# A change to a kernel

A Trainium2 kernel in raw Bass. Each change is traced through the code before it is run; then its result is given, and at the end why.

## The inputs

From the reference program:

~~~python
D_MODEL = 1024
BATCH = 1
SEQ = 256
DEPTH = 1
HEAD_DIM = 64
SWA_HEADS = 4
SWA_KV_HEADS = 2
SWA_WINDOW = 128
SWA_BLOCK = 128
MOBA_HEADS = 4
MOBA_BLOCK = 256
MOBA_TOPK = 3
MOBA_QCHUNK = 64
DN_HEADS = 4
DN_HEAD_DIM = 128
DN_CONV = 4
DN_CHUNK = 64
D_FF = 2816
FFN_CONV = 3
NORM_EPS = 1e-6
NEG_INF = -1e30
SWA_Q = SWA_HEADS * HEAD_DIM
SWA_KV = SWA_KV_HEADS * HEAD_DIM
MOBA_W = MOBA_HEADS * HEAD_DIM
DN_W = DN_HEADS * DN_HEAD_DIM
MIX_WIDTH = SWA_Q + MOBA_W + DN_W
IN_SPLIT_SIZES = (SWA_Q, SWA_KV, SWA_KV, MOBA_W, MOBA_W, MOBA_W, 3 * DN_W, DN_W, DN_HEADS, DN_HEADS)
IN_WIDTH = SWA_Q + 2 * SWA_KV + 3 * MOBA_W + 4 * DN_W + 2 * DN_HEADS
N_META = 16
CHUNK = 128
PAD = CHUNK - N_META
CONF_WIDTH = D_MODEL
CONF_KERNEL = 31
SSM_INNER = 2 * D_MODEL
SSM_HEAD_DIM = 64
SSM_HEADS = SSM_INNER // SSM_HEAD_DIM
SSM_GROUPS = 4
SSM_STATE = 128
SSM_CONV = 7
XBC_WIDTH = SSM_INNER + 2 * SSM_GROUPS * SSM_STATE
N_BRANCHES = 2
N_EXPERTS = 16
CAPACITY_FACTOR = 2
def setup_inputs(seed=0):
    out = dict(first_inputs(seed))
    for name, value in second_inputs(seed + 1).items():
        if name != "x":
            out[name + "_2"] = value
    return out
def setup_inputs(seed=0):
    import zlib
    import numpy as np
    out = dict(_drawn_inputs(seed))
    spreads = {}
    factors = {'ffn_conv_b': 2.843,
     'w_norm_mix_2': 4.709,
     'b_conf_dw_2': 5.786,
     'conf_ln_g_2': 8.0,
     'conf_ln_b_2': 8.0,
     'b_ssm_conv_2': 5.005,
     'ssm_d_2': 8.0,
     'w_ssm_norm_2': 6.922,
     'w_norm_ffn_2': 6.382,
     'w_norm_final_2': 2.951}
    for name, (base, spread) in spreads.items():
        noise = np.random.default_rng([zlib.crc32(name.encode()), seed]).standard_normal(out[name].shape)
        drawn = base * np.exp(spread * noise) if base else spread * noise
        out[name] = __import__('jax').numpy.asarray(drawn.astype(out[name].dtype))
    for name, factor in factors.items():
        out[name] = (out[name] * factor).astype(out[name].dtype)
    return out
~~~

## The kernel

This version passes the check below. Parts that the changes do not touch are left out, as marked.

~~~python
from contextlib import ExitStack
import concourse.bass as bass
from concourse import mybir
F32 = mybir.dt.float32
ALU = mybir.AluOpType
ACT = mybir.ActivationFunctionType
AX = mybir.AxisListType.X
P = 128
S = 256
META = 16
T = META + S
D = 1024
DC = D // P
# ... lines 14 to 17 left out
NH = 8
# ... lines 19 to 21 left out
SH = 32
SG = 4
# ... lines 24 to 29 left out
TOK = [(0, META), (META, P), (META + P, P)]
# ... lines 31 to 37 left out
_n = 0
for _name, _rows in PAR_ROWS:
# ... lines 40 to 46 stand in the diff
    PANELS[_name] = _n
    _n += _count
PANELS_N = _n
# ... lines 50 to 62 stand in the diff
             "aff_turned": ("PX_done", 12), "c0_ready": ("rn_sum", 4), "cb_done": ("bB_done", 2),
             "centred": ("ba_copied", 1), "conf_conv": ("ba_ready", 1), "conf_ready": ("bd_ready", 2),
             "conv6": ("conv_ready", 1), "csig_ready": ("expG_read", 1), "dt_copied": ("gate_w", 1),
             "dt_done": ("ba_done", 1), "dt_exp": ("exps_ready", 2), "dt_ln": ("ez_ready", 1),
             "dt_neg": ("heads_copied", 2), "dt_w": ("kb_ready", 2), "dta_ready": ("mixed_ready", 1),
# ... lines 68 to 72 left out
             "lg_copied": ("scores_read", 2), "lg_done": ("heads_done", 2), "lg_exp": ("raw1_ready", 1),
             "lg_shifted": ("shifted", 2), "ln_ready": ("silu_ready", 2), "m_ready": ("BT_ready", 14),
# ... lines 75 to 86 stand in the diff
        after = {name: count for name, (_, count) in CONTINUES.items()}
        def ev(name):
            name = CONTINUES[name][0] if name in CONTINUES else name
            if name not in events:
                events[name] = ctx.enter_context(nc.semaphore(name))
            return events[name]
        arena = ctx.enter_context(nc.sbuf_tensor("arena", [P, 53000], F32))
# ... lines 94 to 107 left out
        G = [psum[:, 4 + b, :] for b in range(4)]
        hT = cut(DC, T)
        ident, m_gt, m_lt = cut(P), cut(P), cut(P)
        m_le, one_row, m_ge = cut(P), cut(META + P), cut(P)
        ones = one_row[:, 0:P]
        mask_f = arena[:, top[0] - 3 * P - META:top[0] - P - META]
        mask_b = arena[:, top[0] - 2 * P - META:top[0]]
        par = cut(PAR_N)
        esmall = cut(64)
# ... lines 117 to 124 stand in the diff
        def pcol(name, i=0):
            return par[:, PAR[name] + i:PAR[name] + i + 1]
        def pdyn(name, i):
            return par[:, bass.ds(i + PAR[name], 1)]
        uT = cut(DC, T)
# ... lines 130 to 141 left out
        bias = cut(NH, S)
# ... lines 143 to 187 left out
        cc = cut(DC, T)
        raw_cf = cut(16, T)
        gts = raw_cf
        zT = cut(16, T)
        xraw = [cut(6, T + 6) for _ in range(2)]
        gq = [cut(6, T) for _ in range(2)]
# ... lines 194 to 196 left out
        m_f2 = cut(8, P)
        m_b2 = cut(8, T)
# ... lines 199 to 203 left out
        mask_f0, mask_b0, d16 = cut(T), cut(META), cut(META)
# ... lines 205 to 208 left out
        dts = cut(3, 2 * SH)
        rrow = cut(T)
        rep16 = cut(8, META)
        ssum = cut(T)
        assert top[0] <= 53000
# ... lines 214 to 225 stand in the diff
        six = sq.rearrange("p a b -> p (a b)")[:, 0:6 * T].rearrange("p (a b) -> p a b", a=6)
        scr = nc.dram_tensor("scr", [4, 2, 8, T], F32).ap()
# ... lines 228 to 389 left out
        def _(pe):
# ... lines 391 to 422 left out
            def sum_parts(bank, src, chunks, width):
                for c in range(chunks):
                    ins = mm(bank[:, 0:width], ones, src[:, c, 0:width], start=c == 0, stop=c == chunks - 1)
                return ins
# ... lines 427 to 444 left out
            for qb in range(2):
# ... lines 446 to 463 left out
                nt = NH * (qb + 1)
# ... lines 465 to 555 left out
            pe.wait_ge(ev("u_copied"), 1)
# ... lines 557 to 559 left out
            ins.then_inc(ev("st1_done"), 1)
# ... lines 561 to 564 left out
            pe.wait_ge(ev("st1_copied"), 1)
            pe.wait_ge(ev("wT_copied"), 1)
# ... lines 567 to 577 left out
            for b in range(2):
                mm(use(2 + b, "ro_ln", b + 1), ones, sq_dn[:, b * 512:(b + 1) * 512],
                   start=True, stop=True).then_inc(ev("ro_sum"), 1)
            pe.wait_ge(ev("mixed_ready"), 1)
            dense_panels(4, lambda c: mixed[:, c, :], S)
            for norm in range(2):
                pe.wait_ge(ev("sq_ready"), 4 + norm)
                sum_parts(use(norm, "rs_ready", 2 + norm), sq, DC, S).then_inc(ev("sum_ready"), 1)
# ... lines 586 to 603 left out
            sum_parts(use(2, "rs_ready", 4), sq, DC, S).then_inc(ev("sum_ready"), 1)
            pe.wait_ge(ev("sq_ready"), 7)
            sum_parts(use(0, "rs_ready", 5), sq, DC, T).then_inc(ev("sum_ready"), 1)
# ... lines 607 to 616 stand in the diff
                pe.wait_ge(slot_loaded[k], 16 * (m + 1))
                pe.wait_ge(copied[k], m)
# ... lines 619 to 624 left out
            def mid_panels(kinds):
                for kind, _ in kinds:
                    if kind == "out":
                        pe.wait_ge(ev("conf_ready"), after["conf_ready"] + 1)
# ... lines 629 to 656 stand in the diff
                    mm(bank[:, 0:T], flat(sel[:, 8 * g:8 * g + 8, :]), rrow[0:64, :], start=True, stop=True)
                    mm(bank[:, T:T + n0], flat(sel[:, 32 + 8 * g:40 + 8 * g, :]), rrow[0:64, 0:n0], start=True,
                       stop=True).then_inc(ev("meta_done"), 1)
            def ssm_turn(g):
                q = gq[g % 2]
                pe.wait_ge(ev("g6_ready"), after["g6_ready"] + g + 1)
                if g == 0:
                    pe.wait_ge(ev("w0_ready"), after["w0_ready"] + SG)
                for ck, at in ((0, L1), (1, L2)):
                    for b in range(4):
                        ins = nc.tensor.transpose(G[ck][:, b * P:(b + 1) * P], q[:, b, at], ident)
                    ins.then_inc(ev("xt_done"), 1)
                pe.wait_ge(ev("x0_ready"), after["x0_ready"] + g + 1)
                for b in range(4):
                    ins = mm(G[2][:, b * P:(b + 1) * P], x0rep[:, b, :], ident, start=True, stop=True)
                ins.then_inc(ev("xt_done"), 1)
            def ssm_cb(g):
                q = gq[g % 2]
                for ck, lhs in enumerate((q[:, 4, L1], q[:, 4, L2], x0rep[:, 4, :])):
                    pe.wait_ge(ev("x_ready"), after["x_ready"] + 3 * g + ck + 1)
                    ins = mm(G[ck][:, 0:T], lhs, q[:, 5, :], start=True, stop=True)
                ins.then_inc(ev("cb_done"), 1)
            def ssm_y(g):
                pe.wait_ge(ev("m_ready"), after["m_ready"] + g + 1)
                for b in range(4):
# ... lines 682 to 688 left out
                    mm(bank[:, 0:n0], xb[:, 0, b * P:(b + 1) * P], m_b0, start=False, stop=False, skip_group_check=True)
                    ins = mm(bank[:, 0:T], xf[:, 0, b * P:(b + 1) * P], m_f0, start=False, stop=True, skip_group_check=True)
# ... lines 691 to 697 stand in the diff
                into = pair[(base + g) % 2]
                pe.wait_ge(slot_loaded[k], 16 * (n[0] // 2 + 1))
                if j == 0:
                    pe.wait_ge(copied[(base + g) % 2], (base + g) // 2 + (g // 2))
                pe.wait_ge(ev("yn_ready"), 2 * j + 2)
                for b in range(2):
                    for c in range(DC):
                        ins = mm(into[:, b, 0:T], slot8[k][:, c, b * P:(b + 1) * P], zT[:, 8 * j + c, :],
# ... lines 706 to 719 stand in the diff
                    pe.wait_ge(ev("conf_conv"), after["conf_conv"] + 1)
# ... lines 721 to 728 stand in the diff
                    mid_panels(MID_B[g][0:2])
                    if g == 1:
# ... lines 731 to 738 stand in the diff
                    ssm_sum(3)
            for i in range(5, 8):
                out_half(i)
# ... lines 742 to 760 left out
            for q in range(6):
                ck, half = q // 2, q % 2
                t0, nt = TOK[ck]
# ... lines 764 to 784 left out
            def gather(x):
                for c in range(DC):
                    bank = G[2 * (c % 2)]
                    at = x * DC + c
                    if at >= 2:
                        pe.wait_ge(ev("xg_ready"), after["xg_ready"] + at - 1)
# ... lines 791 to 853 left out
        def _(act):
# ... lines 855 to 875 left out
            def sigmoid_ln(tmp, x, name):
                A(tmp, x, ACT.Abs)
                act.drain()
                A(tmp, tmp, ACT.Exp, scale=-1.0)
                act.drain()
                A(tmp, tmp, ACT.Ln, bias=ones[0:tmp.shape[0], 0:1]).then_inc(ev(name + "_ln"), 1)
# ... lines 882 to 945 left out
            for ck, dst in ((0, vn0), (1, vn1)):
                act.wait_ge(ev("u_done"), ck + 1)
                A(dst.rearrange("p a b -> p (a b)"), G[ck], ACT.Copy).then_inc(ev("u_copied"), 1)
            act.wait_ge(ev("wT_done"), 1)
            A(wT.rearrange("p a b -> p (a b)"), G[2], ACT.Copy).then_inc(ev("wT_copied"), 1)
            act.wait_ge(ev("st1_done"), 1)
            A(st1.rearrange("p a b -> p (a b)"), G[3], ACT.Copy).then_inc(ev("st1_copied"), 1)
            for ck in range(2):
# ... lines 954 to 956 left out
                A(oT[:, :, ck * P:(ck + 1) * P], G[ck].rearrange("p (a b) -> p a b", a=4), ACT.Copy).then_inc(ev("o_copied"), 1)
            act.drain()
            A(sq_dn[:, 0:1024], oT.rearrange("p a b -> p (a b)"), ACT.Square).then_inc(ev("sq_ready"), 1)
# ... lines 960 to 962 left out
            for b in range(2):
                act.wait_ge(ev("ro_sum"), b + 1)
                A(ro[:, b * 512:(b + 1) * 512], G[2 + b], ACT.Ln, scale=1.0 / P, bias=eps_t).then_inc(ev("ro_ln"), 1)
            act.drain()
            A(ro, ro, ACT.Exp, scale=-0.5).then_inc(ev("ro_ready"), 1)
# ... lines 968 to 970 left out
            A(sq[:, :, 0:S], mT, ACT.Square).then_inc(ev("sq_ready"), 1)
            norm_scale(2, 0, S)
            act.wait_ge(ev("res_ready"), 1)
            A(sq[:, :, 0:S], hT[:, :, META:T], ACT.Square).then_inc(ev("sq_ready"), 1)
            norm_scale(3, 1, S)
            base = n[0]
            with act.Fori(0, 11) as i:
                for j in range(2):
                    k, m = (base + j) % 2, (base + j) // 2
                    act.wait_ge(panel_done[k], i + (m + 1))
                    A(raw_ff[:, bass.ds(i * 2 + FB * j, 2), 2:2 + S], pair[k][:, :, 0:S], ACT.Copy).then_inc(copied[k], 1)
# ... lines 982 to 985 left out
            with act.Fori(0, 4) as i:
# ... lines 987 to 992 left out
                A(fT[:, bass.ds(i * 2, 2), :], pair[base % 2][:, :, 0:S], ACT.Copy).then_inc(copied[(base + 1) % 2], 1)
            n[0] += 8
            act.drain()
            A(sq[:, :, 0:S], fT, ACT.Square).then_inc(ev("sq_ready"), 1)
            norm_scale(4, 2, S)
            act.wait_ge(ev("h1_ready"), 1)
# ... lines 999 to 1005 stand in the diff
                act.wait_ge(panel_done[k], m + 1)
                A(d, pair[k][:, :, 0:T], ACT.Copy).then_inc(copied[k], 1)
                n[0] += 1
            def copy_mid(kinds):
                for kind, j in kinds:
                    if kind == "xbc":
                        g, b = j // 3, 2 * (j % 3)
                        copy_panel(xraw[g % 2][:, b:b + 2, 3:3 + T])
                    else:
                        copy_panel({"conf": raw_cf, "z": zT, "gate": gts, "out": bcf}[kind][:, 2 * j:2 * j + 2, :])
            def first_taps(g):
                act.drain()
                for b, blk in enumerate((4 * g, 4 * g + 1, 4 * g + 2, 4 * g + 3, g + 16, g + 20)):
                    ins = A(gq[g % 2][:, b, :], xraw[g % 2][:, b, 0:T], ACT.Identity, scale=pcol("ssm_w", blk),
                            bias=pcol("ssm_b", blk))
                ins.then_inc(ev("tap_ready"), 1)
# ... lines 1022 to 1028 left out
            def arg_exp(tmp, name, count, done):
                act.wait_ge(ev(name + "_arg"), count)
                A(tmp, tmp, ACT.Exp).then_inc(ev(done), 1)
            def load_rows(g):
                act.dma_start(flat(rbc.rearrange("p a b c -> p a (b c)")),
                              scr[g].rearrange("(o a) b c -> o (a b c)", o=1).to_broadcast([P, 2 * 8 * T])).then_inc(ev("rbc_loaded"), 16)
            def cross_decays(g):
                act.wait_ge(ev("g6_ready"), after["g6_ready"] + g + 1)
                A(x0rep.rearrange("p b (r s) -> p b r s", r=8),
                  gq[g % 2][:, 0:5, 0:META].unsqueeze(2).to_broadcast([P, 5, 8, META]), ACT.Copy).then_inc(ev("x0_ready"), 1)
# ... lines 1039 to 1043 left out
                for h in range(8):
                    A(m_b2[:, h, 0:META + P], rbc[:, 1, h, 0:META + P], ACT.Exp,
                      bias=nct[:, 1, 32 + 8 * g + h:33 + 8 * g + h])
            def own_decays(g):
# ... lines 1048 to 1051 left out
                A(m_f2, m_f2, ACT.Exp).then_inc(ev("w_done"), 1)
                if g < 3:
                    act.wait_ge(ev("w_done"), after["w_done"] + g + 1)
                    load_rows(g + 1)
            def z_ln(g):
# ... lines 1057 to 1086 stand in the diff
                A(w0[:, g, 0:META], w0[:, g, 0:META], ACT.Exp).then_inc(ev("w0_ready"), 1)
# ... lines 1088 to 1099 stand in the diff
                if g == 3:
                    z_ln(3)
                own_decays(g)
                if g == 3:
                    sigmoid_ln(gate_t, gts[:, 0:DC, :], "gates")
                    act.wait_ge(ev("z_arg"), 4)
                    A(zt_last, zt_last, ACT.Exp).then_inc(ev("z_exp"), 1)
                    act.wait_ge(ev("gates_arg"), 1)
                    A(gts[:, 0:DC, :], gate_t, ACT.Exp).then_inc(ev("gsig_ready"), 1)
# ... lines 1109 to 1111 left out
                else:
# ... lines 1113 to 1119 left out
                    act.wait_ge(ev("y_done"), after["y_done"] + 4 * g + 4)
                    z_ln(g)
                    if g == 1:
                        act.wait_ge(ev("centred"), after["centred"] + 1)
                        A(conf_t, cc, ACT.Square).then_inc(ev("sq_ready"), 1)
# ... lines 1125 to 1131 left out
                    act.wait_ge(ev("conv6"), after["conv6"] + g + 2)
# ... lines 1133 to 1136 left out
                    if g == 1:
                        act.wait_ge(ev("conf_scaled"), 1)
                        for c in range(DC):
                            A(cc[:, c, :], cc[:, c, :], ACT.Identity, bias=pcol("ln_b", c))
                        act.drain()
                    arg_exp(six, "group", g + 2, "sig6")
                    if g == 1:
                        sigmoid_ln(conf_t, cc, "conf")
# ... lines 1145 to 1153 stand in the diff
            act.wait_ge(ev("ssum_ready"), 1)
            A(rs[:, 0:T], ssum, ACT.Ln, scale=1.0 / (2 * D), bias=eps_t)
            act.drain()
            A(rs[:, 0:T], rs[:, 0:T], ACT.Exp, scale=-0.5).then_inc(ev("rs_ready"), 1)
            for i in range(4):
                act.wait_ge(ev("hpart_ready"), i + 1)
                A(sq[:, 2 * i:2 * i + 2, :], hT[:, 2 * i:2 * i + 2, :], ACT.Square).then_inc(ev("hsq_ready"), 1)
            norm_scale(7, 1, T)
            act.dma_start(wfin, a["w_norm_final_2"].rearrange("(a n) -> a n", a=1).to_broadcast([P, D])).then_inc(ev("wfin_loaded"), 16)
            act.wait_ge(ev("hn_turned"), after["hn_turned"] + 2)
            for q in range(6):
                nt = TOK[q // 2][1]
                act.wait_ge(ev("hn_turned"), after["hn_turned"] + q + 1)
                A(hn_tok[0:nt, q // 2, (q % 2) * 512:(q % 2 + 1) * 512], G[2 + q % 2][0:nt, :], ACT.Copy).then_inc(ev("hn_tok_copied"), 1)
                if q == 1:
                    act.wait_ge(ev("lg_shifted"), after["lg_shifted"] + 1)
                    A(lg, lg, ACT.Exp).then_inc(ev("lg_exp"), 1)
            def copy_gathered(x):
                for c in range(DC):
                    act.wait_ge(ev("gathered"), after["gathered"] + x * DC + c + 1)
                    A(xg[:, c, x * HALF:(x + 1) * HALF], G[2 * (c % 2)][:, 0:HALF], ACT.Copy).then_inc(ev("xg_ready"), 1)
            copy_gathered(0)
            def expert(e, first=False):
# ... lines 1177 to 1184 left out
                A(otT[0:CAP, :], G[1][0:CAP, 0:S], ACT.Copy).then_inc(ev("ot_copied"), 1)
                for x in range(2):
                    act.wait_ge(ev("h_turned"), e * 2 + x + 1)
                    A(hx[:, 8 * x:8 * x + 8, :].rearrange("p a b -> p (a b)"), G[3 - 2 * x][:, 0:8 * CAP],
                      ACT.Copy).then_inc(ev("hx_copied"), 1)
# ... lines 1190 to 1203 left out
            A(ss[:, 0:2], ss[:, 0:2], ACT.Exp, scale=-0.5).then_inc(ev("rfin_ready"), 1)
        @block.vector
        def _(dve):
            v = nc.vector
            TS, TT, STT, CP = v.tensor_scalar, v.tensor_tensor, v.scalar_tensor_tensor, v.tensor_copy
            MUL, ADD, SUB, MAX = ALU.mult, ALU.add, ALU.subtract, ALU.max
            def sigmoid_arg(tmp, x, name, count=1):
                dve.wait_ge(ev(name + "_ln"), count)
                STT(tmp, x, 0.0, tmp, ALU.min, SUB).then_inc(ev(name + "_arg"), 1)
# ... lines 1213 to 1355 left out
            for lv in range(7):
                for ck in range(2):
# ... lines 1358 to 1363 left out
                    TT(XT[ck], XT[ck], g3(2 * ck + 1), SUB).then_inc(ev("XT_ready"), 1)
                dve.drain()
            dve.wait_ge(ev("u_copied"), 2)
            dve.wait_ge(ev("ws_done"), 1)
            TT(vn1, vn1, G[2].rearrange("p (a b) -> p a b", a=4), SUB).then_inc(ev("vn1_ready"), 1)
# ... lines 1369 to 1372 left out
            dve.wait_ge(ev("ro_ready"), 1)
# ... lines 1374 to 1381 left out
            residual(mT, "mix_post", META, S).then_inc(ev("res_ready"), 1)
            dve.wait_ge(ev("rs_ready"), 3)
            dve.drain()
            normed(lambda c: uT[:, c, 0:S], lambda c: hT[:, c, META:T], "ffn_pre", S).then_inc(ev("u_ready"), 1)
# ... lines 1386 to 1414 left out
            residual(fT, "ffn_post", META, S).then_inc(ev("h1_ready"), 1)
            dve.wait_ge(ev("rs_ready"), 5)
# ... lines 1417 to 1452 stand in the diff
            def conv6(g, taps):
                for tap in taps:
                    for b, blk in enumerate((4 * g, 4 * g + 1, 4 * g + 2, 4 * g + 3, g + 16, g + 20)):
                        STT(gq[g % 2][:, b, :], xraw[g % 2][:, b, tap:tap + T], pcol("ssm_w", blk + 24 * tap),
                            gq[g % 2][:, b, :], MUL, ADD)
# ... lines 1458 to 1464 left out
            def glu(x):
                return raw_cf[:, 8 * x:8 * x + 8, :].rearrange("p (c h) t -> p c h t", h=2)
            def glu_mul(x):
                dve.wait_ge(ev("glu_exp"), after["glu_exp"] + x + 1)
                TT(cpad[:, 4 * x:4 * x + 4, 15:15 + T], glu(x)[:, :, 0, :], glu_t, MUL).then_inc(ev("cpad_ready"), 1)
            def silu(g):
                dve.wait_ge(ev("sig6"), after["sig6"] + g + 1)
# ... lines 1472 to 1485 stand in the diff
                    TT(t16[:, 0, :], bank[:, 0:n0], d16, MUL)
                    TT(t16[:, 1, :], bank[:, T:T + n0], d16, MUL)
                    dve.drain()
                    v.tensor_reduce(c0[:, 2 * g:2 * g + 2], t16, AX, ADD)
# ... lines 1490 to 1493 left out
                    STT(w0[:, g, 0:n0], bank[:, 0:n0], c0[:, 2 * g:2 * g + 1], tb0, SUB, ALU.min).then_inc(ev("c0_ready"), 1)
                    dve.drain()
            def scaled(dst, bank, ck, off):
                wt = dts[:, ck, off:off + 8].unsqueeze(2).to_broadcast([P, 8, 64])
                return TT(dst[:, ck, :].rearrange("p (h c) -> p h c", h=8), bank.rearrange("p (h c) -> p h c", h=8), wt, MUL)
# ... lines 1499 to 1510 stand in the diff
                    scaled(xb, G[at], ck, 32 + 8 * g).then_inc(ev("x_ready"), 1)
                dve.wait_ge(ev("cb_done"), after["cb_done"] + g + 1)
                TT(cb_f1, G[0][:, n0:T], mask_f, MUL)
                TT(cb_b1, G[0][:, 0:n0 + P], mask_b[:, P:], MUL)
                TT(cb_f2, G[1][:, L2], m_le, MUL)
# ... lines 1516 to 1522 stand in the diff
                TT(m_f2, rbc[:, 0, :, L2], col(1, 0, P), SUB)
                TT(m_b2[:, :, L2], rbc[:, 1, :, L2], col(1, 32, P), SUB)
                dve.drain()
                TT(m_f1[:, :, 0:P], m_f1[:, :, 0:P], m_b1[:, :, n0:n0 + P], ALU.min).then_inc(ev("e_ready"), 1)
                TT(m_f2, m_f2, m_b2[:, :, L2], ALU.min).then_inc(ev("e_ready"), 1)
            def ssm_m(g):
                TT(m_f0, w0[:, g, :], cb_f0, MUL)
                TT(m_b0, w0[:, g, 0:n0], cb_b0, MUL)
                dve.wait_ge(ev("w_done"), after["w_done"] + g + 1)
# ... lines 1532 to 1540 left out
            def ssm_out(g):
                for b in range(4):
                    dve.wait_ge(ev("y_done"), after["y_done"] + 4 * g + b + 1)
                    STT(gq[g % 2][:, b, :], gq[g % 2][:, b, :], d_col[:, 4 * g + b:4 * g + b + 1], G[b][:, 0:T], MUL,
                        ADD).then_inc(ev("y_read"), 1)
            def z_silu(g, tmp):
                zg = zT[:, 4 * g:4 * g + 4, :]
                dve.wait_ge(ev("z_exp"), after["z_exp"] + g + 1)
                TT(zg, zg, tmp, MUL)
            def gated(g):
                zg = zT[:, 4 * g:4 * g + 4, :]
                dve.drain()
                TT(zg, zg, gq[g % 2][:, 0:4, :], MUL).then_inc(ev("yz_ready"), 1)
            dve.wait_ge(ev("pads_ready"), after["pads_ready"] + 1)
            dve.wait_ge(ev("tap_ready"), after["tap_ready"] + 1)
# ... lines 1556 to 1564 stand in the diff
                if g < 2:
                    conf_taps(g)
# ... lines 1567 to 1577 left out
                if g == 1:
                    dve.wait_ge(ev("mean_done"), after["mean_done"] + 1)
                    TS(rs[:, 0:T], G[3][:, 0:T], 1.0 / D, None, MUL).then_inc(ev("mean_read"), 1)
                    dve.drain()
                    TT(cc, cc, rs[:, 0:T].unsqueeze(1).to_broadcast([P, DC, T]), SUB).then_inc(ev("centred"), 1)
                dve.wait_ge(ev("tap_ready"), after["tap_ready"] + g + 2)
# ... lines 1584 to 1587 left out
                dve.nop().then_inc(ev("conv6"), 1)
# ... lines 1589 to 1592 left out
                if g == 1:
                    dve.wait_ge(ev("rs_ready"), 6)
                    dve.drain()
                    normed(lambda c: cc[:, c, :], lambda c: cc[:, c, :], "ln_g", T).then_inc(ev("conf_scaled"), 1)
# ... lines 1597 to 1600 left out
                if g == 1:
                    sigmoid_arg(conf_t, cc, "conf")
                    dve.wait_ge(ev("csig_ready"), after["csig_ready"] + 1)
                    TT(cc, cc, conf_t, MUL).then_inc(ev("conf_ready"), 1)
# ... lines 1605 to 1607 left out
            dve.wait_ge(ev("ssum_done"), after["ssum_done"] + SG)
            TT(ssum, ssum, G[3][:, 0:T], ADD).then_inc(ev("ssum_ready"), 1)
# ... lines 1610 to 1691 left out
            with dve.Fori(0, E) as e:
# ... lines 1693 to 1703 left out
                dve.wait_ge(ev("scattered"), after["scattered"] + e + 1)
                TT(hacc.rearrange("p a b -> p (a b)"), hacc.rearrange("p a b -> p (a b)"),
                   psum[:, 0:4, :].rearrange("p a b -> p (a b)"), ADD).then_inc(ev("acc_done"), 1)
# ... lines 1707 to 1713 left out
def blocks_of(w, first, last):
    import numpy as np
    w = np.asarray(w)[:, first:last]
    rows, cols = w.shape
    v = w.reshape(rows // P, P, cols // PW, PW).transpose(2, 1, 0, 3)
    return v.reshape(cols // PW, P, (rows // P) * PW)
def laid_out(inputs):
# ... lines 1721 to 1723 left out
    w2 = f["w_in_2"][0]
# ... lines 1725 to 1727 left out
    xbc = [block(4096 + P * b) for g in range(SG) for b in (4 * g, 4 * g + 1, 4 * g + 2, 4 * g + 3, 16 + g, 20 + g)]
    conf = [block(h * D + P * c) for c in range(DC) for h in range(2)]
# ... lines 1730 to 1736 left out
        np.stack([middle[kind][j] for kind, j in MID]),
        np.stack([out_parts[h][g] for g, h in SSM_OUT]), blocks_of(f["w_out_2"][0], 0, D)])
# ... lines 1739 to 1748 left out
    par = np.concatenate([f[src[name]].reshape(rows, P) for name, rows in PAR_ROWS]).T
    by_part = lambda w: w.reshape(DC, P, w.shape[1]).transpose(1, 0, 2).reshape(P, DC * w.shape[1])
    rows = lambda v: np.broadcast_to(v.reshape(1, -1), (P, v.size))
# ... lines 1752 to 1759 stand in the diff
            "experts": np.concatenate([gate_up, down], 1), "par_cols": par, "early_cols": early,
            "late_cols": late, "x_cols": x_cols, "w_norm_final_2": f["w_norm_final_2"]}
def kernel(**inputs):
    import numpy as np
# ... lines 1764 to 1775 left out
~~~

## The check

Each version is built for the chip and then run in the instruction-level simulator with its race detector on. The run must end, and the outputs must be finite and agree with the reference within bounds. A version can fail by a data race, a semaphore race, a deadlock, NaN or inf, wrong values, a read of memory that it has not written, or a refusal by the build. The simulator fills memory that was never written with NaN and refuses most reads of bytes that still belong to an earlier tile.

## Change 1, to the kernel above

~~~diff
--- before.py
+++ after.py
@@ -40,7 +40,7 @@
     PAR[_name] = _n
     _n += _rows
 PAR_N = _n
-LATE_N = 784
+LATE_N = 658
 PANELS = {}
 _n = 0
 for _name, _count in [("w_in", 13), ("w_out", 4), ("w_up", 22), ("mid", 40), ("ssm_out", 8), ("w_out_2", 4)]:
@@ -50,13 +50,13 @@
 def _run(kind, first, last):
     return [(kind, j) for j in range(first, last)]
 MID_OPEN = _run("xbc", 0, 3) + _run("conf", 0, 4)
-MID_A = [_run("z", 0, 2) + _run("xbc", 3, 6) + _run("conf", 4, 8),
-         _run("xbc", 6, 9) + _run("gate", 1, 4) + _run("z", 4, 6) + _run("gate", 4, 5),
+MID_A = [_run("z", 0, 2) + _run("xbc", 3, 6) + _run("conf", 4, 8) + _run("z", 2, 3),
+         _run("xbc", 6, 9) + _run("gate", 3, 8) + _run("z", 4, 6),
          _run("out", 0, 3),
-         _run("gate", 7, 8)]
-MID_B = [_run("z", 2, 4) + _run("gate", 0, 1),
+         []]
+MID_B = [_run("z", 3, 4) + _run("gate", 0, 3),
          _run("xbc", 9, 12) + _run("z", 6, 8),
-         _run("out", 3, 4) + _run("gate", 5, 7)]
+         _run("out", 3, 4)]
 MID = MID_OPEN + MID_A[0] + MID_B[0] + MID_A[1] + MID_B[1] + MID_A[2] + MID_B[2] + MID_A[3]
 SSM_OUT = [(0, 0), (1, 0), (0, 1), (1, 1), (2, 0), (2, 1), (3, 0), (3, 1)]
 CONTINUES = {"acc_done": ("LT_ready", 2), "affT_copied": ("XT_ready", 14), "aff_ready": ("X_ready", 12),
@@ -75,12 +75,11 @@
              "mean_done": ("kk_done", 2), "mean_read": ("vn1_ready", 1), "merged_ready": ("vtok_ready", 2),
              "oh_ready": ("oh_ready", 0), "oh_turned": ("kq_done", 2), "pads_ready": ("ffn_pad", 1),
              "pos_turned": ("o_done", 2), "rfin_ready": ("rn_ready", 1), "row_exp": ("ro_ln", 2),
-             "rows_copied": ("wT_copied", 1), "rows_done": ("st1_done", 1), "scattered": ("scattered", 0),
-             "sig6": ("ro_ready", 1), "ssum_done": ("probsT_done", 6), "tap_ready": ("tok_copied", 4),
-             "w0_ready": ("st1_copied", 1), "w_done": ("dec_read", 2), "x0_ready": ("Y_copied", 14),
-             "x_ready": ("PT_done", 14), "xg_ready": ("u_copied", 2), "xt_done": ("ro_sum", 2),
-             "y_done": ("scores_done", 2), "y_read": ("ex12_ready", 2), "ysq_ready": ("aT_ready", 2),
-             "z_exp": ("gate_ln", 1)}
+             "rows_ready": ("st1_done", 1), "scattered": ("scattered", 0), "sig6": ("ro_ready", 1),
+             "ssum_done": ("probsT_done", 6), "tap_ready": ("tok_copied", 4), "w0_ready": ("st1_copied", 1),
+             "w_done": ("dec_read", 2), "x0_ready": ("Y_copied", 14), "x_ready": ("PT_done", 14),
+             "xg_ready": ("u_copied", 2), "xt_done": ("ro_sum", 2), "y_done": ("scores_done", 2),
+             "y_read": ("ex12_ready", 2), "ysq_ready": ("aT_ready", 2), "z_exp": ("gate_ln", 1)}
 def two_blocks(nc, a, out):
     with ExitStack() as ctx:
         events = {}
@@ -117,8 +116,8 @@
         late = cut(LATE_N)
         w_dt = late[:, 0:512].rearrange("p (c n) -> p c n", c=DC)
         w_r = late[:, 512:640].rearrange("p (c n) -> p c n", c=DC)
-        row_dt, row_al = late[:, 640:704], late[:, 704:768]
-        d_col = late[:, 768:784]
+        dt_col, al_col = late[0:64, 640:641], late[0:64, 641:642]
+        d_col = late[:, 642:658]
         slots_iota = cut(CAP)
         dense = [cut(11 * PW) for _ in range(2)]
         base_all = top[0]
@@ -214,12 +213,11 @@
         flat = lambda ap: ap.rearrange("p a b -> p (a b)")
         x0rep = flat(m_b1)[:, 0:5 * P].rearrange("p (a b) -> p a b", a=5)
         zt = flat(m_f1)[:, 0:4 * T].rearrange("p (a b) -> p a b", a=4)
-        sqb = zt
         conf_t = m_b2
-        glu_t = flat(m_b2)[:, 0:4 * T].rearrange("p (a b) -> p a b", a=4)
+        glu_t = cc[:, 4:8, :]
         sel = flat(m_f1)[0:64, 0:64 * META].rearrange("p (a b) -> p a b", a=64)
-        spare = flat(m_f2)
-        dtx, dte, dtw, dta, ndta = [spare[:, 192 * k:192 * (k + 1)].rearrange("p (a b) -> p a b", a=3) for k in range(5)]
+        dtx, dte, dtw, dta, dtr, eq, full_row = [m_b2[0:64, k, :] for k in range(7)]
+        dtrep = flat(m_f2)[0:64, 0:P].rearrange("p (r s) -> p r s", r=8)
         zt_last = flat(xraw[0])[:, 0:4 * T].rearrange("p (a b) -> p a b", a=4)
         gate_t = sq
         mo = cc
@@ -607,10 +605,8 @@
             pe.wait_ge(ev("u_ready"), 3)
             pe.wait_ge(ev("small_loaded"), 16)
             bank = use(1, "dt_copied", 1)
-            for ck, (t0, nt) in enumerate(TOK):
-                for c in range(DC):
-                    ins = mm(bank[0:nt, ck * 64:(ck + 1) * 64], uT[:, c, t0:t0 + nt], w_dt[:, c, :],
-                             start=c == 0, stop=c == DC - 1)
+            for c in range(DC):
+                ins = mm(bank[0:64, 0:T], w_dt[:, c, :], uT[:, c, :], start=c == 0, stop=c == DC - 1)
             ins.then_inc(ev("dt_done"), 1)
             def panel(src):
                 k, m = n[0] % 2, n[0] // 2
@@ -629,28 +625,18 @@
                     panel(cc if kind == "out" else uT)
             n0 = META
             L1, L2 = slice(META, META + P), slice(META + P, T)
-            def decay_rows():
-                pe.wait_ge(ev("dta_ready"), after["dta_ready"] + 1)
-                f, b = G[0][0:64, :], G[1][0:64, :]
-                mm(f[:, L2], dta[:, 2, :], m_le, start=True, stop=True)
-                mm(f[:, L1], ndta[:, 1, :], m_gt, start=True, stop=True)
-                mm(f[:, 0:n0], ndta[:, 1, :], ones[:, 0:n0], start=True, stop=False)
-                mm(f[:, 0:n0], ndta[0:n0, 0, :], m_gt[0:n0, 0:n0], start=False, stop=True)
-                mm(b[:, L2], ndta[:, 2, :], m_lt, start=True, stop=True)
-                mm(b[:, L1], dta[:, 1, :], m_ge, start=True, stop=True)
-                mm(b[:, 0:n0], dta[:, 1, :], ones[:, 0:n0], start=True, stop=False)
-                mm(b[:, 0:n0], dta[0:n0, 0, :], m_ge[0:n0, 0:n0], start=False, stop=True).then_inc(ev("rows_done"), 1)
             def meta_rows():
-                pe.wait_ge(ev("rows_copied"), after["rows_copied"] + 2)
+                pe.wait_ge(ev("rows_ready"), after["rows_ready"] + 1)
                 nc.tensor.transpose(G[2][:, 0:64], rrow[0:64, L1], ident[0:64, 0:64])
                 nc.tensor.transpose(G[2][:, 64:128], rrow[0:64, L2], ident[0:64, 0:64])
+                nc.tensor.transpose(G[2][:, 128:192], dtr[:, L1], ident[0:64, 0:64])
+                nc.tensor.transpose(G[2][:, 192:256], dtr[:, L2], ident[0:64, 0:64])
+                pe.wait_ge(ev("rep_ready"), 2)
+                mm(G[2][:, 256:320], flat(dtrep), ident[0:64, 0:64], start=True, stop=True)
                 r16 = flat(rep16)[0:n0, :]
-                pe.wait_ge(ev("rep_ready"), 1)
-                mm(G[2][:, 128:192], r16, dts[0:n0, 0, :], start=True, stop=True)
-                mm(G[2][:, 192:192 + n0], r16, m_le[0:n0, 0:n0], start=True, stop=True)
-                mm(G[2][:, 192 + n0:192 + 2 * n0], r16, m_ge[0:n0, 0:n0], start=True, stop=True)
-                mm(G[2][:, 192 + 2 * n0:192 + 3 * n0], r16, ident[0:n0, 0:n0], start=True,
-                   stop=True).then_inc(ev("cols_done"), 1)
+                for k, m in enumerate((m_le, m_ge, ident)):
+                    ins = mm(G[2][:, 320 + k * n0:320 + (k + 1) * n0], r16, m[0:n0, 0:n0], start=True, stop=True)
+                ins.then_inc(ev("cols_done"), 1)
                 for g, bank in enumerate((G[0], G[1], G[3], G[2])):
                     if g == 3:
                         pe.wait_ge(ev("cols_copied"), 1)
@@ -691,7 +677,7 @@
                     ins.then_inc(ev("y_done"), 1)
             def ssm_sum(g):
                 pe.wait_ge(ev("ysq_ready"), after["ysq_ready"] + g + 1)
-                sum_parts(G[3], sqb, 4, T).then_inc(ev("ssum_done"), 1)
+                sum_parts(G[3], gq[g % 2], 4, T).then_inc(ev("ssum_done"), 1)
             def out_half(i):
                 g, j = SSM_OUT[i]
                 k = n[0] % 2
@@ -706,14 +692,18 @@
                                  start=j == 0 and c == 0, stop=j == 1 and c == DC - 1)
                 ins.then_inc(panel_done[k], 1)
                 n[0] += 1
-            mid_panels(MID_OPEN[0:5])
-            decay_rows()
-            mid_panels(MID_OPEN[5:6])
+            mid_panels(MID_OPEN[0:3])
             meta_rows()
-            mid_panels(MID_OPEN[6:])
+            mid_panels(MID_OPEN[3:])
             for g in range(SG):
                 ssm_turn(g)
-                mid_panels(MID_A[g][0:1])
+                if g == 3:
+                    base = n[0]
+                    out_half(0)
+                else:
+                    mid_panels(MID_A[g][0:1])
+                if g in (1, 3):
+                    ssm_sum(g - 1)
                 ssm_cb(g)
                 mid_panels(MID_A[g][1:])
                 if g == 1:
@@ -721,8 +711,6 @@
                     sum_parts(G[3], cc, DC, T).then_inc(ev("mean_done"), 1)
                     pe.wait_ge(ev("mean_read"), after["mean_read"] + 1)
                 if g == 3:
-                    base = n[0]
-                    out_half(0)
                     out_half(1)
                 ssm_y(g)
                 if g < 3:
@@ -731,8 +719,10 @@
                         pe.wait_ge(ev("sq_ready"), 8)
                         pe.wait_ge(ev("y_read"), after["y_read"] + 8)
                         sum_parts(G[0], conf_t, DC, T).then_inc(ev("sum_ready"), 1)
-                    ssm_sum(g)
-                    mid_panels(MID_B[g][2:])
+                    mid_panels(MID_B[g][2:4])
+                    if g == 1:
+                        ssm_sum(1)
+                    mid_panels(MID_B[g][4:])
             for i in range(2, 5):
                 out_half(i)
                 if i == 2:
@@ -999,7 +989,7 @@
             A(sq, hT, ACT.Square).then_inc(ev("sq_ready"), 1)
             norm_scale(5, 0, T)
             act.wait_ge(ev("small_loaded"), 16)
-            A(row_al, row_al, ACT.Exp).then_inc(ev("row_exp"), 1)
+            A(al_col, al_col, ACT.Exp).then_inc(ev("row_exp"), 1)
             act.wait_ge(ev("pads_ready"), after["pads_ready"] + 1)
             def copy_panel(d):
                 k, m = n[0] % 2, n[0] // 2
@@ -1057,30 +1047,34 @@
                 sigmoid_ln(zt if g < 3 else zt_last, zT[:, 4 * g:4 * g + 4, :], "z")
             def squares(g):
                 act.wait_ge(ev("yz_ready"), g + 1)
-                A(sqb, zT[:, 4 * g:4 * g + 4, :], ACT.Square).then_inc(ev("ysq_ready"), 1)
+                A(gq[g % 2][:, 0:4, :], zT[:, 4 * g:4 * g + 4, :], ACT.Square).then_inc(ev("ysq_ready"), 1)
                 act.drain()
                 for c in range(4 * g, 4 * g + 4):
                     ins = A(zT[:, c, :], zT[:, c, :], ACT.Copy, scale=pcol("ssm_norm", c))
                 ins.then_inc(ev("yn_ready"), 1)
             A(rep16[0:META, :, :], ident[0:META, 0:META].unsqueeze(1).to_broadcast([META, 8, META]), ACT.Copy)
             A(sel, ident[0:64, 0:64].unsqueeze(2).to_broadcast([64, 64, META]), ACT.Copy).then_inc(ev("rep_ready"), 1)
+            act.wait_ge(ev("dt_done"), after["dt_done"] + 1)
+            A(dtx, G[1][0:64, 0:T], ACT.Identity, bias=dt_col).then_inc(ev("dt_copied"), 1)
             act.wait_ge(ev("dt_neg"), after["dt_neg"] + 1)
             A(dte, dte, ACT.Exp).then_inc(ev("dt_exp"), 1)
-            copy_mid(MID_OPEN[0:1])
             act.wait_ge(ev("dt_w"), after["dt_w"] + 1)
             A(dtw, dtw, ACT.Ln).then_inc(ev("dt_ln"), 1)
-            copy_mid(MID_OPEN[1:3])
-            first_taps(0)
-            copy_mid(MID_OPEN[3:5])
-            act.wait_ge(ev("rows_done"), after["rows_done"] + 1)
-            A(rrow[0:32, :], G[0][0:32, 0:T], ACT.Copy).then_inc(ev("rows_copied"), 1)
-            A(rrow[32:64, :], G[1][32:64, 0:T], ACT.Copy).then_inc(ev("rows_copied"), 1)
-            act.wait_ge(ev("rows_copied"), after["rows_copied"] + 2)
+            copy_mid(MID_OPEN[0:2])
+            act.wait_ge(ev("dtr_ready"), 1)
+            A(dtrep, dtr[:, 0:META].unsqueeze(1).to_broadcast([64, 8, META]), ACT.Copy).then_inc(ev("rep_ready"), 1)
+            act.wait_ge(ev("rows_ready"), after["rows_ready"] + 1)
             for x in range(2):
                 act.dma_start(scr[:, x], rrow[32 * x:32 * x + 32, :]).then_inc(ev("scr_done"), 16)
-            copy_mid(MID_OPEN[5:6])
+            copy_mid(MID_OPEN[2:3])
+            first_taps(0)
             act.wait_ge(ev("scr_done"), 32)
             load_rows(0)
+            copy_mid(MID_OPEN[3:5])
+            act.wait_ge(ev("conv6"), after["conv6"] + 1)
+            sigmoid_ln(six, gq[0], "group")
+            copy_mid(MID_OPEN[5:6])
+            arg_exp(six, "group", 1, "sig6")
             for g, bank in enumerate((G[0], G[1], G[3], G[2])):
                 act.wait_ge(ev("c0_ready"), after["c0_ready"] + g + 1)
                 A(w0[:, g, META:T], bank[:, META:T], ACT.Exp, bias=nc0[:, g:g + 1])
@@ -1088,12 +1082,10 @@
             copy_mid(MID_OPEN[6:7])
             act.drain()
             sigmoid_ln(glu_t, glu_gate(0), "glu")
-            act.wait_ge(ev("conv6"), after["conv6"] + 1)
-            sigmoid_ln(six, gq[0], "group")
-            arg_exp(glu_t, "glu", 1, "glu_exp")
-            arg_exp(six, "group", 1, "sig6")
             for g in range(SG):
                 cross_decays(g)
+                if g == 0:
+                    arg_exp(glu_t, "glu", 1, "glu_exp")
                 copy_mid(MID_A[g][0:2])
                 if g < 2:
                     conf_first_taps(g)
@@ -1145,9 +1137,11 @@
                     copy_mid(MID_B[g][2:3])
                     if g == 1:
                         copy_mid(MID_B[g][3:4])
-                        first_taps(3)
                         arg_exp(conf_t, "conf", 1, "csig_ready")
                         copy_mid(MID_B[g][4:])
+                        first_taps(3)
+                    else:
+                        copy_mid(MID_B[g][3:])
             squares(3)
             act.wait_ge(ev("gates_arg"), 2)
             A(gts[:, DC:2 * DC, :], gate_t, ACT.Exp).then_inc(ev("gsig_ready"), 1)
@@ -1417,36 +1411,34 @@
             dve.drain()
             normed(lambda c: uT[:, c, :], lambda c: hT[:, c, :], "mix2", T).then_inc(ev("u_ready"), 1)
             dve.wait_ge(ev("small_loaded"), 16)
+            v.memset(full_row, 1.0)
             dve.wait_ge(ev("row_exp"), after["row_exp"] + 1)
-            v.memset(dtx, 0.0)
-            dve.drain()
-            dve.wait_ge(ev("dt_done"), after["dt_done"] + 1)
-            for ck, (t0, nt) in enumerate(TOK):
-                ins = TT(dtx[0:nt, ck, :], G[1][0:nt, ck * 64:(ck + 1) * 64], row_dt[0:nt, :], ADD)
-            ins.then_inc(ev("dt_copied"), 1)
-            dve.drain()
+            dve.wait_ge(ev("dt_copied"), after["dt_copied"] + 1)
             STT(dte, dtx, -1.0, dtx, MUL, ALU.min).then_inc(ev("dt_neg"), 1)
             dve.wait_ge(ev("dt_exp"), after["dt_exp"] + 1)
             TS(dtw, dte, 1.0, None, ADD)
             dve.drain()
             TS(dta, dtw, 1.0, None, SUB)
             dve.drain()
-            TS(dts, dta, 0.0, None, ALU.is_equal).then_inc(ev("dt_w"), 1)
-            dve.drain()
-            TT(dta, dta, dts, ADD)
+            TS(eq, dta, 0.0, None, ALU.is_equal).then_inc(ev("dt_w"), 1)
+            dve.drain()
+            TT(dta, dta, eq, ADD)
             dve.drain()
             v.reciprocal(dta, dta)
             dve.wait_ge(ev("dt_ln"), after["dt_ln"] + 1)
-            TT(dtw, dtw, dts, ADD)
+            TT(dtw, dtw, eq, ADD)
             dve.drain()
             TT(dtw, dtw, dta, MUL)
             dve.drain()
             TT(dtw, dtw, dte, MUL)
             dve.drain()
-            STT(dts, dtx, 0.0, dtw, MAX, ADD)
-            dve.drain()
-            TT(ndta, dts, row_al.unsqueeze(1).to_broadcast([P, 3, 64]), MUL)
-            STT(dta, dts, -1.0, row_al.unsqueeze(1).to_broadcast([P, 3, 64]), MUL, MUL).then_inc(ev("dta_ready"), 1)
+            STT(dtr, dtx, 0.0, dtw, MAX, ADD).then_inc(ev("dtr_ready"), 1)
+            dve.drain()
+            TS(dta, dtr, al_col, -1.0, MUL, MUL)
+            dve.drain()
+            v.tensor_tensor_scan(rrow[0:64, :], full_row, dta, 0.0, MUL, ADD)
+            dve.drain()
+            TT(rrow[32:64, :], dta[32:64, :], rrow[32:64, :], SUB).then_inc(ev("rows_ready"), 1)
             bank_of = (G[0], G[1], G[3], G[2])
             n0 = META
             L1, L2 = slice(META, META + P), slice(META + P, T)
@@ -1472,14 +1464,15 @@
                 TT(gq[g % 2], gq[g % 2], six, MUL).then_inc(ev("g6_ready"), 1)
             def meta_tables():
                 dve.wait_ge(ev("cols_done"), 1)
-                TT(dts[:, 0, :].rearrange("p (a b) -> p a b", a=8), G[2][:, 128:192].rearrange("p (a b) -> p a b", a=8),
+                CP(dts[:, 1:3, :], G[2][:, 128:256].rearrange("p (a b) -> p a b", a=2))
+                TT(dts[:, 0, :].rearrange("p (a b) -> p a b", a=8), G[2][:, 256:320].rearrange("p (a b) -> p a b", a=8),
                    mask8.unsqueeze(1).to_broadcast([P, 8, 8]), MUL)
                 cols = G[2][:, 0:128].rearrange("p (a b) -> p a b", a=2)
                 CP(ct, cols)
                 TS(nct, cols, -1.0, None, MUL)
-                CP(mask_f0[:, 0:n0], G[2][:, 192:192 + n0])
-                CP(mask_b0, G[2][:, 192 + n0:192 + 2 * n0])
-                CP(d16, G[2][:, 192 + 2 * n0:192 + 3 * n0]).then_inc(ev("cols_copied"), 1)
+                CP(mask_f0[:, 0:n0], G[2][:, 320:320 + n0])
+                CP(mask_b0, G[2][:, 320 + n0:320 + 2 * n0])
+                CP(d16, G[2][:, 320 + 2 * n0:320 + 3 * n0]).then_inc(ev("cols_copied"), 1)
                 dve.drain()
                 for g, bank in enumerate(bank_of):
                     dve.wait_ge(ev("meta_done"), g + 1)
@@ -1499,12 +1492,6 @@
             def over(row, width):
                 return row.unsqueeze(1).to_broadcast([P, 8, width])
             def ssm_in(g):
-                if g:
-                    dve.wait_ge(ev("ssum_done"), after["ssum_done"] + g)
-                    if g == 1:
-                        CP(ssum, G[3][:, 0:T])
-                    else:
-                        TT(ssum, ssum, G[3][:, 0:T], ADD)
                 for at, ck in enumerate((1, 2, 0)):
                     dve.wait_ge(ev("xt_done"), after["xt_done"] + 3 * g + at + 1)
                     scaled(xf, G[at], ck, 8 * g)
@@ -1516,7 +1503,16 @@
                 TT(cb_b2, G[1][:, 0:T], mask_b, MUL)
                 TT(cb_f0, G[2][:, 0:T], mask_f0, MUL)
                 TT(cb_b0, G[2][:, 0:n0], mask_b0, MUL)
+                if g:
+                    dve.wait_ge(ev("ssum_done"), after["ssum_done"] + g)
+                    if g == 1:
+                        CP(ssum, G[3][:, 0:T])
+                    else:
+                        TT(ssum, ssum, G[3][:, 0:T], ADD)
                 dve.wait_ge(ev("rbc_loaded"), 16 * (g + 1))
+                if g == 0:
+                    sigmoid_arg(glu_t, glu(0)[:, :, 1, :], "glu", 1)
+                    glu_mul(0)
                 col = lambda ck, off, width: ct[:, ck, off + 8 * g:off + 8 * g + 8].unsqueeze(2).to_broadcast([P, 8, width])
                 TT(m_f1[:, :, 0:P], rbc[:, 0, :, L1], col(0, 0, P), SUB)
                 TT(m_b1, rbc[:, 1, :, 0:n0 + P], col(0, 32, n0 + P), SUB)
@@ -1556,9 +1552,7 @@
             conv6(0, range(1, 7))
             dve.nop().then_inc(ev("conv6"), 1)
             meta_tables()
-            sigmoid_arg(glu_t, glu(0)[:, :, 1, :], "glu", 1)
             sigmoid_arg(six, gq[0], "group", 1)
-            glu_mul(0)
             silu(0)
             for g in range(SG):
                 ssm_in(g)
@@ -1752,8 +1746,9 @@
     early = np.concatenate([by_part(f["w_in"][0][:, 3328:3336]), rows(f["swa_sinks"]), rows(f["dn_a_log"]),
                             rows(f["dn_dt_bias"]), np.zeros((P, 52), np.float32)], 1)
     d_skip = np.repeat(f["ssm_d_2"].reshape(16, 2).T, 64, 0)
-    late = np.concatenate([by_part(w2[:, 7168:7232]), by_part(f["w_router_2"][0]), rows(f["ssm_dt_bias_2"]),
-                           rows(f["ssm_a_log_2"]), d_skip], 1)
+    column = lambda v: np.concatenate([v.reshape(64, 1), np.zeros((64, 1), np.float32)])
+    late = np.concatenate([by_part(w2[:, 7168:7232]), by_part(f["w_router_2"][0]), column(f["ssm_dt_bias_2"]),
+                           column(f["ssm_a_log_2"]), d_skip], 1)
     tokens = np.concatenate([f["meta_tokens_2"], f["x"][0]]).T
     x_cols = tokens.reshape(DC, P, T).transpose(1, 0, 2).reshape(P, DC * T)
     return {"panels": panels, "down_panels": np.stack(down_parts, 1).reshape(8, P, 11 * PW),
~~~

### Trace

1. The hunks in order.
 - LATE_N goes from 784 to 658. `row_dt`/`row_al` become 64-row columns `dt_col`/`al_col`, and `d_col` moves to 642.
 - MID lists are reordered. CONTINUES drops rows_copied/rows_done and puts `rows_ready` on st1_done.
 - `sqb` goes, `glu_t` moves to cc[:, 4:8], the dt temporaries move to m_b2, `dtrep` is in m_f2.
 - PE: the dt product is transposed, `decay_rows` is removed, `meta_rows` is rewritten, `ssm_sum` and `out_half(0)` move.
 - ACT: dt bias, `dtrep`, opening order, glu exponent, `squares` into gq, `first_taps(3)` later.
 - DVE: softplus on [64, T], a scan, `dts` from PSUM, the ssum read moved later in `ssm_in` and glu moved into it.
 - Host: `late` is repacked.

2. Packing: 512 + 128 + 1 + 1 + 16 = 658. `column` pads 64 values to 128 rows, and `d_col` is 642:658. The sizes agree.

3. MID count: 7 + 10 + 4 + 10 + 5 + 3 + 1 + 0 = 40. z is 0-2, 3, 4-5, 6-7; gate is 0-2 then 3-7; xbc, conf and out are complete. The 40 matches PANELS. ACT's slices of `MID_A[g][2:]` are in lines left out.

4. dt product: lhsT w_dt[:, c, :] is 128x64, rhs 128x272, so G[1][0:64, 0:272] is one bank (1088 B). ACT reads it after dt_done with `bias=dt_col`, loaded under `small_loaded`. dt_copied is now raised by ACT on gate_w. DVE waits `after + 1` before `dte`, so the producer is ordered before its reader.

5. Softplus: `dte` is -|x|; `dtw` = 1+e; `eq` marks w-1 = 0; the quotient gives log1p; `dtr` = max(x,0)+that. Each DVE pair has a drain or an ACT handshake between. `dta` = dtr * al_col * -1, where al_col was exponentiated before row_exp. Signs agree with the old `STT(dta, dts, -1.0, ...)`.

6. Scan: state = 1*state + dta gives the inclusive sum F. The old forward rows were inclusive sums with a constant at the chunk border; old backward rows were minus the exclusive sum plus a constant. The new `dta - rrow` on rows 32:64 is minus the exclusive sum. Printed uses subtract a column of the same row (`rbc - ct`, bias nct), so the constant cancels. Both inputs of the last TT start at partition 32, the same quadrant. The Trainium skill warns that two SBUF inputs in different quadrants can hang; this pair avoids that. `full_row` is written many drains before its read.

7. meta_rows: transposes of rrow and dtr put 64 columns each at 0, 64, 128, 192; `dtrep` gives out[p,h] = dtr[h, p%16] at 256:320, which is what rep16 times dts produced; three 16-wide blocks end at 368, under 512. `meta_tables` reads the same offsets. PE waits `rep_ready` 2, the second increment following dtrep. Reads of dtr follow rows_ready, raised later than dtr by DVE. One PSUM input per TT.

8. Is m_b2 overwritten while PE still reads dtr? `cross_decays(0)` follows c0_ready, which follows cols_done. DVE's m_f2 write in `ssm_in(0)` follows the same increment. Closed.

9. Opening deadlock? PE: panels 0-2, meta_rows, panels 3-6. ACT: copies 0, 1, waits dtr_ready and rows_ready, copies 2, taps, copies 3-4, waits conv6, copies 5, waits group_arg. Panel 2 needs copy 0, already made. DVE's softplus needs only ACT work that precedes copy 0. PE's `cols_copied` needs conv6(0), which needs first_taps(0), which needs panel 2 only. group_arg comes after meta_tables, whose printed waits are on PE alone. No cycle.

10. glu: `ssm_in(0)` waits rbc_loaded, then glu_ln (raised before ACT's loop), raises glu_arg; ACT runs the exponent after `cross_decays(0)`; DVE multiplies. cross_decays shows a wait on g6_ready; its hidden lines 1039-1043 are not judged. PE's path to cb_done needs panel 7 (copy 5 made) and x0_ready, which ACT raises first in cross_decays. No printed cycle.

11. Does cc[:, 4:8] collide? At g = 0 only cpad chunks 0-3 exist, so the first half is the first convolution; the second half's taps need glu_mul(1)'s output, which also ends the read of glu_t. The bodies are left out, but the wait for that output, which `glu_mul(1)` signals on `cpad_ready`, orders them.

12. gate panels share raw_cf with conf. Gates 0-2 (blocks 0-5) are copied after own_decays(0), after e_ready, after glu_mul(0) on DVE. Gates 3-7 are entries 3-7 of MID_A[1], after conf_first_taps(1), which needs cpad's second half. The read is over by then.

13. Squares into gq: PE's ssm_sum(g) reads gq[g%2], and first_taps(g+2) has no printed wait. Case 0: first_taps(2) lies after own_decays(1), since nothing stands between conf_first_taps and it. ssm_in(1) now takes `ssum_done` before e_ready, so PE has finished gq[0]. Case 1: `copy_mid(MID_B[1][4:])` copies z7, whose panel PE issues after `ssm_sum(1)`; the Trainium skill states that matmuls start and complete in program order, so panel_done proves gq[1] is read. first_taps(3) stands after that copy. Groups 2 and 3 have no later taps.

14. G[3]: ssm_sum(0) at g = 1 follows ysq_ready, hence ssm_out(0)'s read. The mean sum overwrites it, but waits conf_conv, raised by DVE after ssm_in(1) copied ssum. ssm_y(g) waits m_ready, also after that read. At g = 3, ssm_sum(2) waits squares(2), made in ACT's iteration 2. ssm_cb(3) follows it, and DVE waits cb_done then ssum_done. No cycle.

15. out_half(0) earlier: base is still after 40 panels; yn_ready 2 comes from squares(0) and (1). Its copied wait is met in iteration 2. `MID_A[3]` empty makes all slices empty.

16. The removed wait at the head of ssm_in protected sqb in m_f1. Now zt there is read only by DVE's z_silu after z_exp, so m_f1 may be rewritten. xf/xb are protected by y_done in ssm_out.

17. `dtr_ready` is one new semaphore; the total in use cannot be counted from the print.

18. No fault was found. The riskiest access is first_taps(3) over gq[1] against ssm_sum(1), closed by `copy_mid(MID_B[g][4:])` placed before it. The forecast is a pass, with the remaining doubt in left-out slices and aliases.

Verdict before the run: it passes the check (chance of passing: 75 in 100).

### Result

The version passed the check. It also gave the right result on a Trainium2 chip.

## Why change 1 passed

A near version failed with a data race:

~~~text
RaceCondition: Single-core race (core 0)
WRITE(arena) without proper synchronization with prior op READ(arena) which is PE instruction #1878, but this WRITE is only synchronized with PE instructions through #1877.
Prior Instruction I-2155 :  PE Matmult wait:S[aT_ready]>=4 out=[dt.float32@psum_set+3584:[[4096, 128], [1, 272]]] in=[dt.float32@arena_set+33229:[[53000, 128], [1, 272]], dt.float32@arena_set+2688:[[53000, 128], [1, 128]]] start_tensor_calc=True stop_tensor_calc=False tile_size=(128, 128) tile_position=(0, 0) 
[cut]
~~~

From that version to this one:

~~~diff
--- before.py
+++ after.py
@@ -1141,4 +1141,6 @@
                         copy_mid(MID_B[g][4:])
                         first_taps(3)
+                    else:
+                        copy_mid(MID_B[g][3:])
             squares(3)
             act.wait_ge(ev("gates_arg"), 2)
~~~

The place that could most easily have broken is `first_taps(3)`, which writes gq[1] while PE's `ssm_sum(1)` may still be reading it. No direct wait joins the two. In group 1 PE runs `mid_panels(MID_B[g][2:4])`, then `ssm_sum(1)`, then `mid_panels(MID_B[g][4:])`, which is z panel 7. ACT copies that panel before `first_taps(3)`. The Trainium skill says matmuls complete in program order, so its panel_done covers the sum.

This holds only if ACT copies every panel. `MID_B[0]` has four entries, and `copy_mid(MID_B[g][2:3])` stops before index 3. The added `else: copy_mid(MID_B[g][3:])` copies gate 2; at g = 2 it is empty.

Without it ACT's n[0] lags by one, so the copy meant for z 7 waits for z 6's panel, issued before the sum. The message agrees: `aT_ready>=4` is ysq_ready 2 + 2, group 1; psum offset 3584 is bank 7, G[3]; #1878 is a first matmul of four, and the write is ordered only through #1877, likely z 6's last. The writer is cut; it is likely `first_taps(3)`. The missing copy would also shift later panels' data.

The trace in hindsight. The forecast was right. Step 13 decided it: z 7's panel_done closes the gq[1] reuse. It took for granted that ACT copies every panel; step 3 counted the panels as 40 but did not count the ACT copies of `MID_B[0]`, where the near version broke.

Step 16 is false: "read only by DVE's z_silu after z_exp". ACT also reads zt, in `sigmoid_ln` and the z exponent, and DVE's z argument step may; z_silu is at most the last reader.

Steps 10 to 14 rest partly on left-out lines. The call of `first_taps(2)` is among them, but step 13's place for it is sound: it needs xbc 8, which is `MID_A[1][2]`, and by the line numbers `own_decays(1)` comes right after `conf_first_taps(1)`, before that copy. The pass settles the slice doubt and, for the simulator's schedule, the aliases of step 18. The reported chip result was right.

To carry over. When panels are regrouped between lists and one engine's copy count orders a buffer's reuse, check for each loop trip that the consumer's slices cover every entry, since one skipped copy shifts every later wait by a panel.
